# A change to a kernel

A Trainium2 kernel in Tile. Each change is traced through the code before it is run; then its result is given, and at the end why.

## The inputs

From the reference program:

~~~python
D_MODEL = 1024
BATCH = 1
SEQ = 1024
DEPTH = 2
SB_HEADS = 8
SB_HEAD_DIM = 64
SB_WIDTH = SB_HEADS * SB_HEAD_DIM
RET_HEADS = 4
RET_HEAD_DIM = 128
RET_WIDTH = RET_HEADS * RET_HEAD_DIM
EVEN_IN = 3 * SB_WIDTH + 4 * RET_WIDTH
GLA_HEADS = 4
GLA_DK = 128
GLA_DV = 256
GLA_K_WIDTH = GLA_HEADS * GLA_DK
GLA_V_WIDTH = GLA_HEADS * GLA_DV
GLA_GATE_RANK = 16
GLA_GATE_TAU = 16.0
ODD_IN = 2 * GLA_K_WIDTH + 2 * GLA_V_WIDTH + GLA_GATE_RANK
D_FF = 2816
CONV_WIDTH = 3
Q_BLOCK = 128
RET_CHUNK = 128
GLA_CHUNK = 64
ROPE_BASE = 10000.0
EPS = 1e-6
N_EVEN = (DEPTH + 1) // 2
N_ODD = DEPTH // 2
kernel_name = "hybrid_stickbreak_retention_gla_convffn"
_drawn_inputs = setup_inputs
def setup_inputs(seed: int = 0) -> dict:
    key = jax.random.key(seed)
    ks = jax.random.split(key, 20)
    f32 = jnp.float32
    def nrm(k, shape, scale):
        return jax.random.normal(k, shape, f32) * scale
    return {
        'x': nrm(ks[0], (BATCH, SEQ, D_MODEL), 1.0),
        'mix_norm_g': 1.0 + nrm(ks[1], (DEPTH, D_MODEL), 0.02),
        'even_w_in': nrm(ks[2], (N_EVEN, D_MODEL, EVEN_IN), D_MODEL ** -0.5),
        'sb_q_gain': 1.0 + nrm(ks[3], (N_EVEN, SB_HEAD_DIM), 0.02),
        'sb_k_gain': 1.0 + nrm(ks[4], (N_EVEN, SB_HEAD_DIM), 0.02),
        'ret_out_gain': 1.0 + nrm(ks[5], (N_EVEN, RET_HEAD_DIM), 0.02),
        'even_w_out': nrm(ks[6], (N_EVEN, SB_WIDTH + RET_WIDTH, D_MODEL), (SB_WIDTH + RET_WIDTH) ** -0.5),
        'odd_w_in': nrm(ks[7], (N_ODD, D_MODEL, ODD_IN), D_MODEL ** -0.5),
        'gla_w_alpha': nrm(ks[8], (N_ODD, GLA_GATE_RANK, GLA_K_WIDTH), GLA_GATE_RANK ** -0.5),
        'gla_b_alpha': nrm(ks[9], (N_ODD, GLA_K_WIDTH), 0.1),
        'gla_out_gain': 1.0 + nrm(ks[10], (N_ODD, GLA_DV), 0.02),
        'odd_w_out': nrm(ks[11], (N_ODD, GLA_V_WIDTH, D_MODEL), GLA_V_WIDTH ** -0.5),
        'ffn_norm_g': 1.0 + nrm(ks[12], (DEPTH, D_MODEL), 0.02),
        'ffn_w_up': nrm(ks[13], (DEPTH, D_MODEL, 2 * D_FF), D_MODEL ** -0.5),
        'ffn_conv_w': nrm(ks[14], (DEPTH, CONV_WIDTH, D_FF), CONV_WIDTH ** -0.5),
        'ffn_conv_b': nrm(ks[15], (DEPTH, D_FF), 0.01),
        'ffn_w_down': nrm(ks[16], (DEPTH, D_FF, D_MODEL), D_FF ** -0.5),
    }
def setup_inputs(seed=0):
    import zlib
    import numpy as np
    out = dict(_drawn_inputs(seed))
    spreads = {}
    factors = {'sb_q_gain': 8.0,
     'sb_k_gain': 8.0,
     'ret_out_gain': 4.598,
     'gla_b_alpha': 2.909,
     'gla_out_gain': 6.198,
     'ffn_norm_g': 2.784,
     'ffn_conv_b': 7.837}
    for name, (base, spread) in spreads.items():
        noise = np.random.default_rng([zlib.crc32(name.encode()), seed]).standard_normal(out[name].shape)
        drawn = base * np.exp(spread * noise) if base else spread * noise
        out[name] = __import__('jax').numpy.asarray(drawn.astype(out[name].dtype))
    for name, factor in factors.items():
        out[name] = (out[name] * factor).astype(out[name].dtype)
    return out
~~~

## The kernel

This version passes the check below. Parts that the changes do not touch are left out, as marked.

~~~python
import contextlib
import functools
import itertools
import numpy as np
import concourse.bass as bass
import concourse.tile as tile
from concourse import mybir
F32 = mybir.dt.float32
F32R = mybir.dt.float32r
BF16 = mybir.dt.bfloat16
AF = mybir.ActivationFunctionType
ALU = mybir.AluOpType
PSUM = bass.MemoryType.PSUM
P = 128
T = 1024
D = 1024
NC = 8
NF = 22
EPS = 1e-6
HALVES = (slice(0, 512), slice(512, 1024))
# ... lines 21 to 33 left out
class Trunk:
# ... lines 35 to 39 left out
    def pj(self, name, tag="pj"):
# ... lines 41 to 50 left out
    def load_weight(self, src, cols=D):
        parts = []
        for o in range(0, cols, 512):
            n = min(512, cols - o)
            raw = self.wp.tile([P, 512], F32, tag="wr", name="wr", bufs=6)[:, :n]
            self.nc.sync.dma_start(raw, src[:, o:o + n])
            parts.append(raw)
        return parts
    def operand(self, x, engine=None):
        nc = self.nc
        n = x.shape[1]
        hi = self.wp.tile([P, 512], F32R, tag="wh", name="wh", bufs=6)[:, :n]
        self.last_hi = nc.scalar.copy(hi, x).ins
        lo = self.wp.tile([P, 512], F32R, tag="wl", name="wl", bufs=6)[:, :n]
        self.last_lo = (engine or nc.gpsimd).tensor_tensor(lo, x, hi.bitcast(F32), op=ALU.subtract).ins
        return hi, lo
    def split_weight(self, src, cols=D):
        return [self.operand(raw) for raw in self.load_weight(src, cols)]
    def unit(self, ps, ops, half, c, m=P, last=NC - 1):
# ... lines 70 to 72 left out
        hi, lo = ops[c // per]
# ... lines 74 to 77 left out
    def begin(self, gen):
        if gen is not None:
            wait = next(gen, None)
            if wait is not None:
                self.pending.append([wait, gen])
# ... lines 83 to 92 left out
    def split_parts(self, srcs, ops):
        for raw in [r for src in srcs for r in self.load_weight(src)]:
            ops.append(self.operand(raw, self.split_engine))
            yield
    def work(self, units, then=None):
        for (srcs, body), after in zip(units, [u[0] for u in units[1:]] + [then]):
# ... lines 99 to 107 left out
            for i, _ in enumerate(body(ops)):
# ... lines 109 to 118 left out
    def project(self, src, evac, tag="pj"):
        def body(ops):
            for half in range(2):
                ps = self.pj("pj", tag)
                for c in range(NC):
                    self.unit(ps, ops, half, c)
                    if c == NC - 1:
                        self.begin(evac(half, ps))
                    yield
        return [src], body
    def unit_tok(self, o, ws, tb, c, start):
        nc = self.nc
        hi, lo = ws[c // 2]
        w = slice((c % 2) * 256, (c % 2 + 1) * 256)
        t = slice(tb * P, (tb + 1) * P)
# ... lines 134 to 136 left out
    def project_tok(self, srcs, evac, tags=()):
        def body(ws):
            for tp in range(4):
                ps = self.pj("pv", tags[tp] if tp < len(tags) else "pj")
                for k in range(2):
                    for c in range(NC):
                        self.unit_tok(ps[:, k * 256:(k + 1) * 256], ws, 2 * tp + k, c, c == 0)
                        if k == 1 and c == NC - 1:
                            self.begin(evac(tp, ps))
# ... lines 146 to 158 stand in the diff
        nc.vector.tensor_tensor(lo, x, hi.bitcast(F32), op=ALU.subtract)
        ps = self.stat(name)
        nc.tensor.matmul(ps, self.ones_r, hi, start=True, stop=False)
        nc.tensor.matmul(ps, self.ones_r, lo, start=False, stop=True)
        return ps
    def rsqrt(self, out, mean, tmp, k=1.0):
        nc = self.nc
        nc.scalar.activation(out, mean, AF.Ln, scale=k, bias=self.eps)
        self.last_exp = nc.scalar.activation(out, out, AF.Exp, scale=-0.5).ins
        nc.vector.scalar_tensor_tensor(tmp, mean, EPS / k, out, op0=ALU.add, op1=ALU.mult)
        nc.vector.scalar_tensor_tensor(tmp, tmp, -0.5 * k, out, op0=ALU.mult, op1=ALU.mult)
# ... lines 170 to 175 stand in the diff
    def square_sum(self, h, on_pool=False, add_on_pool=False, halves=(0, 1)):
        nc = self.nc
        add = (nc.gpsimd if add_on_pool else nc.vector).tensor_tensor
        for i in halves:
            s, ssum = HALVES[i], self.ssum[i]
            if self.first_sq[i]:
                nc.scalar.activation(ssum, h[:, s], AF.Square)
                self.first_sq[i] = False
                continue
            if self.ntmp is None:
                sq = self.np_.tile([P, 512], F32, tag=self.ntag, name="nsq", bufs=self.nbufs)
# ... lines 187 to 193 left out
            add(ssum, ssum, sq, op=ALU.add)
    def norm_chunk(self, c, h, gi):
# ... lines 196 to 199 left out
        hi, lo = [self.xs.tile([P, T], F32R, tag="xs", name=n, bufs=16) for n in ("xhi", "xlo")]
        for s in HALVES if c == 0 else (slice(0, T),):
            nc.scalar.activation(hi[:, s], h[:, s], AF.Copy, scale=g)
            nc.vector.scalar_tensor_tensor(lo[:, s], h[:, s], g, hi[:, s].bitcast(F32), op0=ALU.mult, op1=ALU.subtract)
        self.xhi.append(hi)
        self.xlo.append(lo)
    def norm_half(self, c, h, gi, half):
# ... lines 207 to 211 left out
        nc.scalar.activation(self.xhi[c][:, s], h[:, s], AF.Copy, scale=g)
        nc.vector.scalar_tensor_tensor(self.xlo[c][:, s], h[:, s], g, self.xhi[c][:, s].bitcast(F32),
                                       op0=ALU.mult, op1=ALU.subtract)
        self.square_sum(h, add_on_pool=True, halves=(half,))
    def norm_end(self, tok):
        nc = self.nc
# ... lines 218 to 224 stand in the diff
            ps = self.stat("pt")
            for tb in range(NC):
                nc.tensor.matmul(ps[:, tb:tb + 1], self.ssum[tb // 4][:, tb % 4 * P:(tb % 4 + 1) * P],
                                 self.ones_d[:, 0:1], start=True, stop=True)
            self.rstd_tok = self.cp.tile([P, NC], F32, tag="rstdt", name="rstdt", bufs=1)
            tmp = self.np_.tile([P, NC], F32, tag="ntmpt", name="ntmpt", bufs=1)
            self.rsqrt(self.rstd_tok, ps[:, :NC], tmp)
    def out_left(self, wsrc, d, get, engine, early):
        nc = self.nc
        raw = {}
        def load(k):
            unit, o = {"11": (d, 0), "12": (d, 512), "21": (d + 4, 0), "22": (d + 4, 512)}[k]
            raw[k] = get(k) if k in ("21", "22") else self.wp.tile([P, 512], F32, tag="wr", name="wr", bufs=6)
            nc.sync.dma_start(raw[k], wsrc[unit][:, o:o + 512])
        def operand(k):
            return self.operand(raw[k], engine)
        def add(o, a, b, op=ALU.subtract):
            nc.gpsimd.tensor_tensor(raw[o], raw[a], raw[b], op=op)
        def sums():
            load("21")
            load("22")
            raw["s2"] = get("s2")
# ... lines 247 to 268 left out
    def out_lefts(self, wsrc, ds, n, engine=None, early=False):
        def get(i):
            def f(k):
                if i == 0 and k != "s2" and engine is None and not early:
                    return self.wp.tile([P, 512], F32, tag="wr", name="wr", bufs=6)
                return self.lg.tile([P, 512], F32, tag="glo" if k == "22" or (i == 0 and k == "21") else "ghi",
                                    name="wr", bufs=3)
            return f
        ops = [self.out_left(wsrc, d, get(i), engine, early) for i, d in enumerate(ds)]
# ... lines 278 to 282 left out
    def out_sum(self, cat, k, c, engine):
# ... lines 284 to 290 left out
        engine.tensor_tensor(o, a, b, op=ALU.subtract)
    def out_hi(self, cat, k, c):
# ... lines 293 to 296 left out
        return self.nc.scalar.copy(self.right[c][k][0], b).ins
    def out_lo(self, cat, k, c, engine):
        i, j = c, c + 4
        b = cat[i if k in (1, 5, 7) else j][:, HALVES[k in (3, 5, 6)]]
        hi, lo = self.right[c][k]
        return engine.tensor_tensor(lo, b, hi.bitcast(F32), op=ALU.subtract).ins
# ... lines 303 to 312 left out
    def out_first(self, cat, res, norm, mm, gate):
# ... lines 314 to 317 left out
        self.slot = {(c, k): o + c for k, o in ((7, 0), (5, 4), (4, 8), (1, 12), (2, 16), (3, 20), (6, 24))
                     for c in range(4)}
# ... lines 320 to 326 left out
        group = self.out_group((0, 1), self.lefts, self.h, res, True)
        H = functools.partial(self.out_hi, cat)
        L = functools.partial(self.out_lo, cat)
        with tc.manual_schedule(engines=self.MANUAL):
            for c in range(4):
                sm(5, c, g)
            next(norm)
            next(norm)
# ... lines 335 to 338 left out
            next(norm)
            for c in range(4):
                L(1, c, g if c == 3 else v)
            for _ in norm:
# ... lines 343 to 346 left out
            next(group)
# ... lines 348 to 365 left out
        return group
    def out_group(self, ds, ops, h, res, part, cs=range(4)):
# ... lines 368 to 370 left out
        begin = {}
# ... lines 372 to 386 left out
        def sums(block, bank, end):
            for p, d in enumerate(ds):
                d, s = d + (4 if block[0] == "2" else 0), HALVES[block[1] == "2"]
                if (block, p) not in begin:
                    begin[block, p] = h[d][:, s] if not part else \
                        self.rr.tile([P, 512], F32, tag="rr", name="rr", bufs=8)
                    nc.sync.dma_start(begin[block, p], res[d][:, s])
                x = begin[block, p]
# ... lines 395 to 417 left out
    def sb_qk(self, pool, begin=None):
# ... lines 419 to 422 left out
        def split(st, s, ts, key):
# ... lines 424 to 427 left out
            for hd in range(2):
# ... lines 429 to 431 left out
                nc.vector.scalar_tensor_tensor(low, st[own], gain[own], t.bitcast(F32), op0=ALU.mult, op1=ALU.subtract)
# ... lines 433 to 435 left out
        def evac(tp, ps):
            if begin and tp > 1:
                e = [begin() for _ in range(2)]
            else:
                e = [pool.tile([P, 512], F32, tag=t, name=t, bufs=2) for t in ("e0", "e1")]
            es[tp] = e[0]
            rt = self.rstd_tok[:, 2 * tp:2 * tp + 2]
            for j in range(2):
                js = slice(j * 256, (j + 1) * 256)
                nc.scalar.activation(e[1][:, js], ps[:, js], AF.Square, scale=rt[:, j:j + 1])
            r = pool.tile([P, 8], F32, tag="r8", name="r8", bufs=4)
            nc.vector.tensor_reduce(r, e[1].rearrange("p (a b) -> p a b", b=64), axis=mybir.AxisListType.X, op=ALU.add)
            rt = rt.unsqueeze(2).broadcast_to([P, 2, 4])
            if begin:
                nc.vector.tensor_scalar(r, r, 1.0 / 64, None, op0=ALU.mult)
                m, r = r, pool.tile([P, 8], F32, tag="r9", name="r9", bufs=4)
                self.rsqrt(r, m, m)
                nc.vector.tensor_tensor(r.rearrange("p (a b) -> p a b", b=4), r.rearrange("p (a b) -> p a b", b=4), rt, op=ALU.mult)
                yield 1
            else:
                nc.vector.tensor_scalar(r, r, 1.0 / 64, EPS, op0=ALU.mult, op1=ALU.add)
                nc.gpsimd.tensor_tensor(r, r, self.mhalf.broadcast_to([P, 8]), op=ALU.pow)
                r3 = r.rearrange("p (a b) -> p a b", b=4)
                nc.gpsimd.tensor_tensor(r3, r3, rt, op=ALU.mult)
                yield W1
            nc.vector.tensor_tensor(e[0].rearrange("p (a b) -> p a b", b=64), ps.rearrange("p (a b) -> p a b", b=64),
                                    r.unsqueeze(2).broadcast_to([P, 8, 64]), op=ALU.mult)
            if tp % 2 == 0:
                return
            s = HALVES[tp // 2]
            yield W2
            for i, ts in enumerate((q, k)):
                st = self.stat("st")
                for j in range(4):
                    o = j % 2 * 256 + i * P
                    nc.tensor.transpose(st[:, j * P:(j + 1) * P], es[tp - 1 + j // 2][:, o:o + P], self.ident)
                split(st, s, ts, i)
                yield W3
        return q, k, evac
    def sb_attend(self, q, k, v, vc, cat, pool):
# ... lines 476 to 502 left out
        def back(w, qb, hd, b, e, end):
            n = e - b
            tp = self.psum.tile([P, 512], F32, tag="T", name="T", bufs=2)
            for j in range(n // P):
                js = slice(j * P, (j + 1) * P)
                nc.tensor.transpose(tp[:, js], w[:, js], self.ident)
            wt = pool.tile([P, 512], F32, tag="wt", name="wt", bufs=2)
            (nc.vector.tensor_copy if hd else nc.scalar.copy)(wt[:, :n], tp[:, :n])
# ... lines 511 to 536 left out
    def ret_rope(self, src, pool):
        nc = self.nc
        rot = self.lp.tile([P, T], F32, tag="L", name="rot", bufs=10)
        def evac(half, ps):
            s = HALVES[half]
            t = pool.tile([P, 512], F32, tag="e0", name="e0", bufs=2)
            u = pool.tile([P, 512], F32, tag="e1", name="e1", bufs=2)
            nc.vector.tensor_tensor(t, ps, self.cos[:, s], op=ALU.mult)
            nc.vector.tensor_tensor(u[0:64], ps[64:128], self.sin[64:128, s], op=ALU.mult)
            nc.vector.tensor_tensor(u[64:128], ps[0:64], self.sin[0:64, s], op=ALU.mult)
            nc.gpsimd.tensor_tensor(rot[:, s], t, u, op=ALU.add)
        return rot, self.project(src, evac)
    def ret_attend(self, h, q, k, v, vc, cat, pool, com):
# ... lines 550 to 554 left out
        for s in HALVES:
            tp = self.psum.tile([P, 512], F32, tag="T", name="kzT", bufs=2)
            for j in range(4):
                o = s.start + j * P
                nc.tensor.transpose(tp[:, j * P:(j + 1) * P], k[:, o:o + P], self.ident)
            nc.scalar.activation(kz[:, s], tp, AF.Copy, scale=zeta)
            yield 1
        state = None
        for half, s in enumerate(HALVES):
            sc = self.psum.tile([P, 512], F32, tag="T", name="sc", bufs=2)
# ... lines 565 to 599 left out
            def norm(s=s, sq=sq, o=o, last=(h == 3 and half == 1)):
                hi = com.tile([P, 512], F32R, tag="e0", name="e4h", bufs=2) if last else \
                    pool.tile([P, 512], F32R, tag="e4", name="e4h", bufs=1)
                lo = pool.tile([P, 512], F32R, tag="e2", name="e6", bufs=1)
                nc.scalar.copy(hi, sq)
                nc.vector.tensor_tensor(lo, sq, hi.bitcast(F32), op=ALU.subtract)
                yield 2
                ps = self.stat("rs")
                nc.tensor.matmul(ps, self.ones_r, hi, start=True, stop=False)
                nc.tensor.matmul(ps, self.ones_r, lo, start=False, stop=True)
                yield 1
                e = pool.tile([P, 512], F32, tag="e4", name="e4", bufs=1)
                ex = self.epsxi[:, h * P:(h + 1) * P].unsqueeze(1).broadcast_to([P, 4, P])
                nc.vector.scalar_tensor_tensor(sq.rearrange("p (a b) -> p a b", b=P),
                                               ps.rearrange("p (a b) -> p a b", b=P), 8.0, ex,
                                               op0=ALU.mult, op1=ALU.add)
                nc.scalar.activation(e, sq, AF.Ln)
                nc.scalar.activation(e, e, AF.Exp, scale=-0.5)
                yield 2
                nc.vector.tensor_tensor(sq, sq, e, op=ALU.mult)
                nc.vector.scalar_tensor_tensor(sq, sq, -0.5, e, op0=ALU.mult, op1=ALU.mult)
                nc.vector.tensor_tensor(o, o, e, op=ALU.mult)
                if h == 3:
                    nc.vector.scalar_tensor_tensor(cat[:, s], sq, 1.5, o, op0=ALU.add, op1=ALU.mult)
                else:
                    nc.vector.scalar_tensor_tensor(o, sq, 1.5, o, op0=ALU.add, op1=ALU.mult)
                    nc.gpsimd.tensor_tensor(cat[:, s], cat[:, s], o, op=ALU.mult)
            if h == 3 and half == 1:
                self.last_norm = norm()
            else:
                self.begin(norm())
    def gate_products(self):
        ps = [self.pj("pj") for _ in range(2)]
# ... lines 633 to 642 left out
    def gate(self, cat, res, pool, ps, mm):
        nc, norm = self.nc, self.last_norm
        self.lefts = self.out_lefts(self.a["wo_e"], (0, 1), 2)
        u = [None, None]
        def evac(half, step):
            s = HALVES[half]
            if step == 0:
                t = pool.tile([P, 512], F32, tag="e0", name="e0", bufs=2)
                nc.vector.tensor_tensor(t, ps[half], self.rstd[:, s], op=ALU.mult)
                u[half] = t
                i = nc.scalar.activation(t, t, AF.Silu)
                if half == 1:
                    with self.tc.issue_after(i.ins):
                        nc.scalar.preload_act_table_set("natural_log_exp_and_others")
                return i.ins
            else:
                return nc.vector.tensor_tensor(cat[7][:, s], cat[7][:, s], u[half], op=ALU.mult).ins
        return self.out_first(cat, res, norm, mm, evac)
    def mixer_constants(self, pool, even=True):
# ... lines 662 to 664 left out
        self.zeros = pool.tile([P, 1], F32, name="zeros")
        self.ident_bf = pool.tile([P, P], BF16, name="ident_bf")
        self.mneg = pool.tile([P, P], BF16, name="mneg")
        neg = self.wp.tile([P, 512], F32, tag="wr", name="neg", bufs=6)[:, :P]
        nc.sync.dma_start(neg, a["con"][:, 2 * P:])
        nc.vector.tensor_copy(self.ident_bf, self.ident)
# ... lines 671 to 677 stand in the diff
        def values(com, u, tags=()):
            v = com.tile([P, NC, 256], F32, tag="v", name="v", bufs=2)
            def evac(tp, ps):
                for tb in (2 * tp, 2 * tp + 1):
                    nc.scalar.activation(v[:, tb, :], ps[:, tb % 2 * 256:(tb % 2 + 1) * 256], AF.Copy,
                                         scale=self.rstd_tok[:, tb:tb + 1])
            return v, self.project_tok([a["we_v"][u, 0], a["we_v"][u, 1]], evac, tags)
        with tc.tile_pool(name="lp", bufs=1, reuse_waits="tile") as self.lp, \
                tc.tile_pool(name="com", bufs=1, reuse_waits="tile") as com:
            self.mixer_constants(com)
            with tc.tile_pool(name="sb", bufs=1, reuse_waits="tile") as pool:
                def qk(p):
                    free = iter(("w", "wt", "w", "wt"))
                    def begin():
                        t = next(free)
# ... lines 693 to 699 stand in the diff
                    def evac(half, ps):
                        c = cat[4 + h][:, HALVES[half]]
                        nc.vector.tensor_tensor(c, ps, self.rstd[:, HALVES[half]], op=ALU.mult)
                        t = com.tile([P, 512], F32, tag="e1", name="sg", bufs=2)
                        self.gate_sig = nc.scalar.activation(t, c, AF.Sigmoid).ins
                        nc.gpsimd.tensor_tensor(c, c, t, op=ALU.mult)
                    return self.project(a["we_t"][8 + h], evac)
# ... lines 707 to 719 left out
                ROT(nc).tensor_tensor(self.cos, self.cos, self.rstd, op=ALU.mult)
                ROT(nc).tensor_tensor(self.sin, self.sin, self.rstd, op=ALU.mult)
# ... lines 722 to 742 left out
            with tc.tile_pool(name="ret", bufs=1, reuse_waits="tile") as pool:
# ... lines 744 to 767 left out
                group = self.gate(cat, res, com, ps, mm)
        return cat, group
# ... lines 770 to 779 left out
    def direct(self, c, k, x, g):
        nc = self.nc
        hi, lo = self.right[c][k] = self.op(self.slot[c, k])
        nc.scalar.activation(hi, x, AF.Copy, scale=g)
        nc.vector.scalar_tensor_tensor(lo, x, g, hi.bitcast(F32), op0=ALU.mult, op1=ALU.subtract)
    def gla_split(self, k, c, x, engine):
        nc = self.nc
        hi, lo = self.right[c][k] = self.op(self.slot[c, k])
        i = nc.scalar.copy(hi, x)
        engine.tensor_tensor(lo, x, hi.bitcast(F32), op=ALU.subtract)
        return i.ins
    def gla_mixed(self, cs, h, keep=()):
# ... lines 792 to 794 left out
        for i, c in enumerate(cs):
            ga, gb = [self.gains[:, 2 * NC + d:2 * NC + d + 1] for d in (c, c + 4)]
            x, y, z = h[c][:, t1], keep[i] if keep else h[c][:, t2], h[c + 4][:, t2]
            t[c] = x, y, z
            nc.vector.tensor_scalar(x, x, ga, None, op0=ALU.mult)
            nc.vector.scalar_tensor_tensor(y, h[c][:, t2], ga, x, op0=ALU.mult, op1=ALU.subtract)
            nc.vector.scalar_tensor_tensor(z, z, gb, y, op0=ALU.mult, op1=ALU.subtract)
            t2_hi = self.t2_hi = self.gla_split(6, c, z, nc.vector)
        yield
        for c in cs:
            x, y, z = t[c]
            nc.vector.tensor_tensor(x, z, x, op=ALU.subtract)
# ... lines 807 to 810 left out
        for c in cs:
            z, w = t[c][2], h[c + 4][:, t1]
            gb = self.gains[:, 2 * NC + c + 4:2 * NC + c + 5]
            nc.vector.scalar_tensor_tensor(w, w, gb, z, op0=ALU.mult, op1=ALU.subtract)
            self.gla_split(4, c, w, nc.vector)
    def pair_raw(self, u, v):
        raw = {}
        for k, src, s in (("11", u, 0), ("21", v, 0), ("22", v, 1), ("12", u, 1)):
            raw[k] = self.load_weight(src[:, s * 512:(s + 1) * 512], 512)[0]
        return raw
    def project_pair(self, u, v, fin, pool, s2, ahead=False):
# ... lines 822 to 830 left out
                banks[bank] = self.psum.tile([P, 512], F32, tag="T" if bank == "z" else "pj", name="pp", bufs=2)
# ... lines 832 to 843 left out
        nc.scalar.copy(p, product("x", 1))
# ... lines 845 to 847 left out
        nc.scalar.copy(p2, product("x", 6))
        yield
        nc.scalar.copy(p7, product("z", 7))
# ... lines 851 to 857 left out
    def value_operands(self, hp, s):
# ... lines 859 to 861 left out
        raw = {}
        for k, src in (("11", u[0]), ("21", v[0]), ("22", v[1]), ("12", u[1])):
            raw[k] = self.load_weight(src[:, cs], 512)[0]
        return self.up_operands(raw, self.wp.tile([P, 512], F32, tag="wr", name="ws", bufs=6))
    def gla_values(self, s, ops, vt):
# ... lines 867 to 884 left out
        def out(bank, t, cols, first=False):
            for i in range(4):
# ... lines 887 to 889 left out
                if first and s == 0:
                    nc.scalar.copy(o, ps)
# ... lines 892 to 913 left out
    def gla_decay(self, h, ga, pool, fac):
# ... lines 915 to 917 left out
        for s in HALVES:
            ps = self.stat("al", ("st", "O")[s.start > 0])
            nc.tensor.matmul(ps, self.walpha[:, h * P:(h + 1) * P], ga[:, s], start=True, stop=True)
# ... lines 921 to 925 left out
            nc.vector.tensor_tensor(sp, l, sp, op=ALU.subtract)
            nc.vector.tensor_tensor_scan(sp, self.reset, sp, 0.0, op0=ALU.mult, op1=ALU.add)
        sp3 = ek.rearrange("p (a b) -> p a b", b=P)
        nc.vector.tensor_tensor(fac[:, :7], sp3[:, :7, 127], sp3[:, :7, 63], op=ALU.subtract)
# ... lines 930 to 933 left out
        nc.vector.tensor_tensor(sp3, sp3, mid.unsqueeze(2).broadcast_to([P, NC, P]), op=ALU.subtract)
        nc.scalar.activation(eq, ek, AF.Exp, scale=-1.0 / 16)
        nc.scalar.activation(ek, ek, AF.Exp, scale=1.0 / 16)
        nc.vector.tensor_tensor(eq, eq, self.rstd, op=ALU.mult)
        nc.gpsimd.tensor_tensor(ek, ek, self.rstd2, op=ALU.mult)
# ... lines 939 to 949 left out
    def gla_gates(self, h, o, pool, s2, later=None):
        nc = self.nc
        def fin(block, x):
# ... lines 953 to 955 left out
            nc.vector.tensor_tensor(t, x, self.rstd[:, s], op=ALU.mult)
# ... lines 957 to 966 left out
    def gla_attend(self, h, q, k, v, fac, pool):
# ... lines 968 to 970 left out
        cat = [self.ap.tile([P, T], F32, tag="ac", name="go", bufs=8) for _ in range(2)]
        for s in HALVES:
            tp = self.psum.tile([P, 512], F32, tag="z", name="gkT", bufs=2)
            for j in range(4):
                o = s.start + j * P
                nc.tensor.transpose(tp[:, j * P:(j + 1) * P], k[:, o:o + P], self.ident)
            nc.scalar.copy(kt[:, s], tp)
        state = None
        for half, s in enumerate(HALVES):
            sc = self.psum.tile([P, 512], F32, tag="T", name="gsc", bufs=2)
# ... lines 981 to 1024 left out
    def odd_mixer(self, start, dec, outs, res):
        nc, tc, a = self.nc, self.tc, self.a
        def pool(name, side="left"):
            return tc.alloc_tile_pool(name=name, bufs=1, side=side, reuse_waits="tile")
        h, first, mixed, keep = start
        def decay_input():
            raw = self.load_weight(a["wod_a"], P)[0].rearrange("p (c m) -> p c m", m=16)
            w = self.wp.tile([P, 512], F32R, tag="wh", name="wa", bufs=6)[:, :256]
            w3 = w.rearrange("p (c m) -> p c m", m=32)
# ... lines 1034 to 1040 stand in the diff
                    c += 4 * (k in (2, 3))
                    nc.tensor.matmul(o[:32], w[:, c * 32:c * 32 + 32], hi, start=(first and c % 4 == 0), stop=False,
                                     skip_group_check=True)
                    nc.tensor.matmul(o[:16], w[:, c * 32:c * 32 + 16], lo, start=False, stop=(last and c % 4 == 3),
                                     skip_group_check=True)
            add(ps[0], 1, True, True)
            nc.scalar.copy(t, ps[0][:32])
            add(ps[1], 2, True, True)
            add(ps[0], 5, False, False)
# ... lines 1050 to 1056 stand in the diff
        for _ in self.gla_values(0, first, v[0]):
            pass
        t2_hi = self.t2_hi
        for i, (x, half) in enumerate(self.late):
            with self.tc.issue_after(t2_hi) if i > 1 else contextlib.nullcontext():
                self.square_sum(x, add_on_pool=False, halves=(half,))
        self.norm_end(False)
        keep.release()
        self.np_.release()
        ops = self.value_operands(0, 1)
        ops = itertools.chain([next(ops) for _ in range(1)], ops)
        p1 = pool("gla1")
        fac = [p1.tile([P, NC], F32, name=f"fac{h}") for h in range(4)]
        self.mixer_constants(p1, False)
        for _ in self.gla_mixed((2, 3), h):
            pass
# ... lines 1073 to 1087 stand in the diff
            e[h] = self.gla_decay(h, ga, dp, fac[h])
            if h > 0:
                for i, t in enumerate(e[h]):
                    nc.sync.dma_start(dec[2 * h - 2 + i], t)
# ... lines 1092 to 1100 stand in the diff
        step(7)
        self.gla_qk(0, *e[0], p1, s2())
        decay(3)
        dp.release()
        p2 = pool("gla2")
        later = []
        for h in range(4):
            if h > 0:
                e[h] = [self.ap.tile([P, T], F32, tag="ac", name="e", bufs=8) for _ in range(2)]
                for i, t in enumerate(e[h]):
# ... lines 1111 to 1128 left out
        cat = []
# ... lines 1130 to 1135 left out
        old, self.slot = self.right, dict(zip([(c, k) for k in (1, 2, 3, 6, 7, 5, 4) for c in range(4)], free))
# ... lines 1137 to 1139 left out
        hi, lo = functools.partial(self.out_hi, cat), functools.partial(self.out_lo, cat)
# ... lines 1141 to 1154 left out
        group = self.out_group((0, 1), [itertools.chain(iter(m), o) for m, o in zip(self.made, self.lefts)],
                               self.h, res, True, (0, 1, 3, 2))
        with tc.manual_schedule(engines=self.MANUAL):
# ... lines 1158 to 1195 left out
            next(group)
# ... lines 1197 to 1203 left out
            next(group)
# ... lines 1205 to 1224 left out
            next(group)
# ... lines 1226 to 1232 left out
            next(group)
# ... lines 1234 to 1237 left out
            for _ in group:
# ... lines 1239 to 1241 left out
    def ffn_direct(self, c, k, h, gi):
# ... lines 1243 to 1245 left out
        hi, lo = self.right[c][k] = self.op(self.slot[c, k])
        nc.scalar.activation(hi, h[d][:, s], AF.Copy, scale=g)
        nc.vector.scalar_tensor_tensor(lo, h[d][:, s], g, hi.bitcast(F32), op0=ALU.mult, op1=ALU.subtract)
    def ffn_mixed(self, cs, h, gi, tmp):
# ... lines 1250 to 1253 left out
        def split(c, k, x, engine):
            hi, lo = self.right[c][k] = self.op(self.slot[c, k])
            i = nc.scalar.copy(hi, x)
            j = engine.tensor_tensor(lo, x, hi.bitcast(F32), op=ALU.subtract)
            return i.ins, j.ins
        for c in cs:
            ga, gb = [self.gains[:, gi * NC + d:gi * NC + d + 1] for d in (c, c + 4)]
            x, y, z = t[c] = tmp(c)
            v.tensor_scalar(x, h[c][:, t1], ga, None, op0=ALU.mult)
            v.scalar_tensor_tensor(y, h[c][:, t2], ga, x, op0=ALU.mult, op1=ALU.subtract)
            v.scalar_tensor_tensor(z, h[c + 4][:, t2], gb, y, op0=ALU.mult, op1=ALU.subtract)
            split(c, 6, z, v)
        for c in cs:
            x, y, z = t[c]
            v.tensor_tensor(x, z, x, op=ALU.subtract)
# ... lines 1269 to 1271 left out
        for c in cs:
            z = t[c][2]
            gb = self.gains[:, gi * NC + c + 4:gi * NC + c + 5]
            v.scalar_tensor_tensor(z, h[c + 4][:, t1], gb, z, op0=ALU.mult, op1=ALU.subtract)
            last = split(c, 4, z, v)
        return last
    def up_weights(self, layer, j):
        a = self.a
        raw = {}
        for k, unit, s in (("11", j, 0), ("21", NF + j, 0), ("22", NF + j, 1), ("12", j, 1)):
            raw[k] = self.load_weight(a["wup"][layer, unit][:, s * 512:(s + 1) * 512], 512)[0]
        return raw
    def up_operands(self, raw, s2):
        g = self.nc.gpsimd.tensor_tensor
        a11, a12, a21, a22 = [raw[k] for k in ("11", "12", "21", "22")]
        yield self.operand(a11)
        yield self.operand(a12)
        g(a21, a11, a21, op=ALU.subtract)
        g(s2, a22, a21, op=ALU.subtract)
# ... lines 1291 to 1295 left out
        g(a12, a12, s2, op=ALU.subtract)
        yield self.operand(a12)
    def ffn_up(self, layer, j, pools, gout, stores, first=None, mid=None, stats=None):
# ... lines 1299 to 1331 left out
        nc.scalar.copy(p, x)
# ... lines 1333 to 1337 left out
        nc.scalar.copy(p2, product("x", 6))
        nc.scalar.copy(p7, product("z", 7))
# ... lines 1340 to 1345 left out
        ev(u[:, 2:514], u[:, 2:514], self.rstd[:, t1], ALU.mult)
        ev(u[:, 514:], product("x", 3), self.rstd[:, t2], ALU.mult)
# ... lines 1348 to 1351 left out
        ev(uc, uc, self.rstd, ALU.mult)
# ... lines 1353 to 1358 left out
    def load_a(self, g, k, m):
# ... lines 1360 to 1363 left out
        if k in ("11", "12"):
            t = self.wp.tile([P, 512], F32, tag="wr", name="wr", bufs=6)
# ... lines 1366 to 1369 left out
    def load_b(self, g, k, m):
# ... lines 1371 to 1374 left out
        if k in ("11", "21"):
            t = self.lg.tile([P, 512], F32, tag={"11": "ghi", "21": "glo"}[k], name="gb", bufs=3)
# ... lines 1377 to 1380 left out
    def mix_a(self, g, k, m):
        tt = self.nc.gpsimd.tensor_tensor
        a11, a21, a22 = [self.da[g, m, i] for i in ("11", "21", "22")]
        if k == 1:
            tt(a21, a11, a21, op=ALU.subtract)
        else:
            s2 = self.da[g, m, "s2"] = self.da.get((g, m, "s2")) or self.stage_a(g, m, "s2")
            tt(s2, a22, a21, op=ALU.subtract)
    def mix_b(self, g, m):
# ... lines 1390 to 1393 left out
        tt(b12, b22, b12, op=ALU.subtract)
        tt(t2, b12, b11, op=ALU.add)
    def prep_a(self, g, k, m):
# ... lines 1397 to 1402 left out
        elif k == 3:
            tt(a12, a12, s2, op=ALU.subtract)
# ... lines 1405 to 1409 left out
    def prep_b(self, g, k, m):
# ... lines 1411 to 1415 left out
        if k == 5:
            tt(b11, b22, t2, op=ALU.subtract)
        elif k == 4:
            tt(b21, b21, t2, op=ALU.subtract)
        x = {1: b11, 2: b21, 6: t2, 7: b12, 5: b11, 4: b21, 3: b22}[k]
        hi, lo = self.op(self.dslot[m, k])
        nc.scalar.copy(hi, x)
        tt(lo, x, hi.bitcast(F32), op=ALU.subtract)
# ... lines 1424 to 1428 left out
    def ffn_down(self, h, after, before_last):
# ... lines 1430 to 1455 left out
        for i, (g, k) in enumerate(steps):
# ... lines 1457 to 1475 left out
    def layer(self, cat, group, wout, res, gi, layer, after, final, gsp):
# ... lines 1477 to 1484 left out
        if not final:
# ... lines 1486 to 1492 left out
            with contextlib.ExitStack() as st:
                for i in self.after:
                    st.enter_context(tc.issue_after(i))
                for k in (None, 7, 5, 4):
                    if k is not None:
                        self.out_right(cat, k, range(4))
                    next(group, None)
        begin = self.last_sum
        for _ in self.out_group((2, 3), self.out_lefts(wout, (2, 3), 0, nc.vector), h, res, False):
# ... lines 1502 to 1504 left out
        self.slot = dict(zip([(c, k) for c in range(2) for k in (1, 2, 3, 6, 7, 5, 4)] +
                             [(c, k) for k in (1, 3, 2, 6, 7, 5, 4) for c in (2, 3)], free))
# ... lines 1507 to 1511 left out
        self.norm_begin(self.lg, 3, ("glo", "glo", "glo"))
        t = wk[1].tile([P, T], F32, tag="uc", name="nsq", bufs=1)
        self.ntmp = [t[:, s] for s in HALVES] + [self.lg.tile([P, 512], F32, tag="glo", name="nsq", bufs=3)]
        def tmp(c):
            if c < 3:
                return [self.lg.tile([P, 512], F32, tag="ghi", name="bt", bufs=3) for _ in range(3)]
            u, v = [wk[1].tile([P, T], F32, tag="g", name="bt", bufs=2) for _ in range(2)]
            return u[:, :512], u[:, 512:], v[:, :512]
        for c in range(2):
            with tc.issue_after(begin):
# ... lines 1522 to 1535 left out
        first = [ops, mid, lambda: self.norm_end(False)]
# ... lines 1537 to 1585 left out
        def before_last():
            if not final:
# ... lines 1588 to 1593 left out
                self.norm_begin(self.lg, 3, ("ghi", "ghi", "glo"))
# ... lines 1595 to 1608 left out
        mixed = self.gla_mixed((0, 1), h, [self.lg.tile([P, 512], F32, tag="ghi", name="y", bufs=3),
# ... lines 1610 to 1612 left out
    def run(self):
        nc, tc, a = self.nc, self.tc, self.a
        with tc.tile_pool(name="cp", bufs=1) as self.cp, \
                tc.tile_pool(name="ap", bufs=1) as self.ap, \
                tc.tile_pool(name="wp", bufs=1) as self.wp, \
                tc.tile_pool(name="dp", bufs=1, space=bass.MemoryType.DRAM) as dp:
            self.psum = tc.alloc_tile_pool(name="psm", bufs=1, space=PSUM)
# ... lines 1620 to 1626 left out
            ps = self.psum.tile([P, 512], F32, tag="T", name="warm", bufs=2)
            for _ in range(WARM):
                nc.tensor.matmul(ps[:, :P], warm, warm, start=True, stop=True)
            wpre = []
            h = []
            for c in range(NC):
                t = self.ap.tile([P, T], F32, tag="ac", name="x", bufs=8)
                if c == 0:
                    wraw = self.load_weight(a["we_v"][4, 0][:, :512], 512)
                    wpre.append(self.operand(wraw[0], nc.vector))
# ... lines 1637 to 1642 left out
                if c == 1:
                    wpre.append(self.operand(wraw[0]))
                if c == 3:
                    wpre += self.split_weight(a["we_v"][4, 1])
            self.ones_r = cp.tile([P, P], F32R, name="ones_d")
            self.ones_d = self.ones_r.bitcast(F32)
            ones = self.wp.tile([P, 512], F32, tag="wr", name="ones", bufs=6)[:, :P]
            nc.vector.memset(ones, 1.0 / 1024)
            nc.vector.tensor_copy(self.ones_r, ones)
# ... lines 1652 to 1661 left out
            nc.vector.tensor_scalar(self.cols[:, 0:1], self.cols[:, 0:1], 0.125, None, op0=ALU.mult)
            spill = [dp.tile([P, T], F32, name=f"spill{c}") for c in range(NC)]
            with tc.tile_pool(name="nrm0", bufs=1, reuse_waits="tile") as np_:
                self.norm_begin(np_, 4)
                for c in range(NC + LAG):
                    if c < NC:
                        self.norm_chunk(c, h[c], 0)
# ... lines 1669 to 1677 stand in the diff
                self.gla_block(d, HALVES.index(s), h[d])
            def after1(d, s, h):
                nc.sync.dma_start(self.out[d * P:(d + 1) * P, s], h[d][:, s])
            start = self.layer(cat, group, a["wo_e"], res, 1, 0, after0, False, gsp)
            dec = [dp.tile([P, T], F32, name=f"dec{i}") for i in range(6)]
            outs = [dp.tile([P, T], F32, name=f"outs{i}") for i in range(6)]
# ... lines 1684 to 1686 left out
def _units(w, m):
    k, n = w.shape
    return np.ascontiguousarray(
        w.reshape(NC, P, n // m, m).transpose(2, 1, 0, 3).reshape(n // m, P, NC * m))
def _units_tok(w):
    k, n = w.shape
    return np.ascontiguousarray(
        w.reshape(2, 4, P, n // 256, 256).transpose(3, 0, 2, 1, 4).reshape(n // 256, 2, P, 1024))
def _constants():
    con = np.zeros((P, 3 * P), np.float32)
    j = np.arange(P)[:, None]
    i = np.arange(P)[None, :]
    con[:, :P] = j == i
    con[:, P:2 * P] = i >= j
    con[:, 2 * P:] = np.where(i >= j, -2.0 ** 100, 0.0)
    inv = np.float32(10000.0) ** (-np.arange(64, dtype=np.float32) / np.float32(64))
    ang = (np.arange(T, dtype=np.float32)[None, :] * inv.astype(np.float32)[:, None]).astype(np.float32)
    cos, sin = np.cos(ang.astype(np.float64)), np.sin(ang.astype(np.float64))
    rope = np.stack([np.concatenate([cos, cos]), np.concatenate([sin, -sin])]).astype(np.float32)
    lg = np.log1p(-np.exp2(-5.0 - np.arange(4)))
    pos = np.arange(P)
    zeta = np.exp(lg[:, None] * (127 - pos)) * 128.0 ** -0.5
    dcol = np.exp(-lg[:, None] * (pos + 1)) * 128.0 ** -0.5
    epsxi = EPS * np.exp(-2 * lg[:, None] * (pos + 1))
    epsxi = np.broadcast_to(epsxi.reshape(1, 512), (P, 512))
    return (con, rope, zeta.T.astype(np.float32), dcol.T.astype(np.float32),
            np.ascontiguousarray(epsxi.astype(np.float32)))
def _layout(i):
    f = {k: np.asarray(v) for k, v in i.items()}
# ... lines 1716 to 1718 left out
    cols = np.zeros((P, 24), np.float32)
# ... lines 1720 to 1726 left out
    gains = np.stack([f["mix_norm_g"][0], f["ffn_norm_g"][0], f["mix_norm_g"][1], f["ffn_norm_g"][1]])
    conv = np.concatenate([f["ffn_conv_w"], f["ffn_conv_b"][:, None, :]], axis=1)
    return {
        "xT": np.ascontiguousarray(f["x"][0].T).reshape(NC, P, T),
        "gains": np.ascontiguousarray(gains.reshape(4, NC, P).transpose(2, 0, 1).reshape(P, 32)),
        "cols": cols,
# ... lines 1733 to 1739 stand in the diff
        "wo_e": _units(f["even_w_out"][0], P),
        "wod_t": _units(np.concatenate([wo[:, 0:1024], wo[:, 2048:3072]], axis=1), P),
        "wod_v": _units_tok(wo[:, 1024:2048]),
        "wod_a": _units(wo[:, 3072:3088], 16)[0],
        "wo_o": _units(f["odd_w_out"][0], P),
        "wup": np.stack([_units(f["ffn_w_up"][l], P) for l in range(2)]),
        "wdn": f["ffn_w_down"].reshape(2, NF, P, D),
    }
def kernel(**inputs):
# ... lines 1749 to 1758 left out
    return np.ascontiguousarray(r.results[0]["out_0_dram"].T)[None]
~~~

## The check

Each version is built for the chip and then run in the instruction-level simulator with its race detector on. The run must end, and the outputs must be finite and agree with the reference within bounds. A version can fail by a data race, a semaphore race, a deadlock, NaN or inf, wrong values, a read of memory that it has not written, or a refusal by the build. The simulator fills memory that was never written with NaN and refuses most reads of bytes that still belong to an earlier tile. Tile gives a tile its slot at its first write; tiles of one tag take their slots in the order in which the code first writes them, while other ready work may be reordered; a deadlock over slots is found when the kernel is built.

## Change 1, to the kernel above

~~~diff
--- before.py
+++ after.py
@@ -146,13 +146,14 @@
                         if c % 2:
                             yield
         return srcs, body
-    def project_tok_chunks(self, ws, evac):
+    def project_tok_chunks(self, ws, norm):
         pss = [self.psum.tile([P, 512], F32, tag=t, name="pv", bufs=2) for t in ("pj", "pj", "z", "z")]
         for c in range(NC):
             for tb in range(NC):
                 self.unit_tok(pss[tb // 2][:, tb % 2 * 256:(tb % 2 + 1) * 256], ws, tb, c, c == 0 and tb % 2 == 0)
-        for tp, ps in enumerate(pss):
-            self.begin(evac(tp, ps))
+                if c == NC - 1 and tb == 4:
+                    norm()
+        return pss
     def mean(self, name, x, hi, lo):
         nc = self.nc
         nc.scalar.copy(hi, x)
@@ -170,6 +171,7 @@
         nc.vector.scalar_tensor_tensor(out, tmp, 1.5, out, op0=ALU.add, op1=ALU.mult)
     def norm_begin(self, pool, bufs=1, tags=("ssum0", "ssum1", "nsq")):
         self.np_, self.nbufs, self.ntag, self.ntmp = pool, bufs, tags[2], None
+        self.lotag = "ghi" if tags[0] == "glo" else "glo"
         self.ssum = [pool.tile([P, 512], F32, tag=t, name="ssum", bufs=bufs if tags[0] == tags[1] else 1)
                      for t in tags[:2]]
         self.first_sq = [True, True]
@@ -218,7 +220,15 @@
         self.rstd = self.cp.tile([P, T], F32, tag="rstd", name="rstd", bufs=1)
         for s, ssum, tag in zip(HALVES, self.ssum, ("st", "O")):
             ps = self.stat("pn", tag)
-            nc.tensor.matmul(ps, self.ones_d, ssum, start=True, stop=True)
+            if tok:
+                nc.tensor.matmul(ps, self.ones_d, ssum, start=True, stop=True)
+            else:
+                hi = self.np_.tile([P, 512], F32R, tag="glo", name="shi", bufs=3)
+                lo = self.np_.tile([P, 512], F32R, tag=self.lotag, name="slo", bufs=3)
+                nc.scalar.copy(hi, ssum)
+                nc.vector.tensor_tensor(lo, ssum, hi.bitcast(F32), op=ALU.subtract)
+                nc.tensor.matmul(ps, self.ones_r, hi, start=True, stop=False)
+                nc.tensor.matmul(ps, self.ones_r, lo, start=False, stop=True)
             tmp = self.np_.tile([P, 512], F32, tag=self.ntag, name="ntmp", bufs=self.nbufs)
             self.rsqrt(self.rstd[:, s], ps, tmp)
         if tok:
@@ -671,7 +681,7 @@
         nc.vector.tensor_copy(self.mneg, neg)
         nc.vector.memset(self.zeros, 0.0)
         self.zeros = self.zeros.broadcast_to([P, 512])
-    def even_mixer(self, wpre, res):
+    def even_mixer(self, pss, res):
         nc, tc, a = self.nc, self.tc, self.a
         self.pending, self.ahead, self.split_engine = [], None, None
         cat = [self.ap.tile([P, T], F32, tag="ac", name="cat", bufs=8) for _ in range(NC)]
@@ -693,7 +703,8 @@
                         return pool.tile([P, 512], F32, tag=t, name=t, bufs=3 if t == "w" else 2)
                     q, k, evac = self.sb_qk(com, begin if p == 0 else None)
                     if p == 0:
-                        self.project_tok_chunks(wpre, evac)
+                        for tp, ps in enumerate(pss):
+                            self.begin(evac(tp, ps))
                         return q, k
                     return q, k, self.project_tok([a["we_v"][4 + p, 0], a["we_v"][4 + p, 1]], evac)
                 def raw_gate(h):
@@ -1034,7 +1045,7 @@
             nc.scalar.copy(w3[:, :, :16], raw)
             nc.gpsimd.tensor_tensor(w3[:, :, 16:], raw, w3[:, :, :16].bitcast(F32), op=ALU.subtract)
             ps = [self.pj("pa") for _ in range(2)]
-            t = self.wp.tile([P, 512], F32, tag="wr", name="t", bufs=6)[:32]
+            t = self.rstd2[:32, :512]
             def add(o, k, first, last):
                 for c in range(4):
                     hi, lo = self.right[c][k]
@@ -1050,7 +1061,11 @@
             add(ps[0], 3, False, True)
             nc.vector.tensor_tensor(t, ps[1][:32], t, op=ALU.add)
             for x, s in zip((t, ps[0][:32]), HALVES):
-                nc.vector.tensor_tensor(ga[:, s], x, self.rstd[:32, s], op=ALU.mult)
+                raw = dp.tile([32, 512], F32, tag="gr", name="gr", bufs=1)
+                nc.vector.tensor_tensor(raw, x, self.rstd[:32, s], op=ALU.mult)
+                nc.scalar.copy(ga[:32, s], raw)
+                nc.scalar.copy(ga[64:, s], raw)
+                nc.vector.tensor_tensor(ga[32:64, s], raw, ga[:32, s].bitcast(F32), op=ALU.subtract)
         v = [self.vp.tile([P, NC, 512], F32, tag="v", name="gv", bufs=1)]
         for _ in mixed:
             pass
@@ -1073,15 +1088,18 @@
         def s2():
             return p1.tile([P, 512], F32, tag="s2", name="s2", bufs=1)
         dp = pool("dec")
-        ga = dp.tile([32, T], F32, tag="ga", name="ga")
-        self.walpha = dp.tile([32, 512], F32, name="walpha")
-        nc.sync.dma_start(self.walpha, a["walpha"])
+        ga = dp.tile([96, T], F32R, tag="ga", name="ga")
+        self.walpha = dp.tile([96, 512], F32R, name="walpha")
+        raw = dp.tile([96, 512], F32, tag="gr", name="walpha", bufs=1)
+        nc.sync.dma_start(raw, a["walpha"])
+        nc.scalar.copy(self.walpha, raw)
+        nc.gpsimd.tensor_tensor(self.walpha[64:], raw[64:], self.walpha[64:].bitcast(F32), op=ALU.subtract)
         self.reset = dp.tile([P, 512], BF16, name="reset")
         nc.vector.memset(self.reset, 1.0)
         nc.vector.memset(self.reset.rearrange("p (a b) -> p a b", b=P)[:, :, 0:1], 0.0)
         self.rstd2 = dp.tile([P, T], F32, name="rstd2")
+        decay_input()
         nc.vector.tensor_tensor(self.rstd2, self.rstd, self.rstd, op=ALU.mult)
-        decay_input()
         work = self.gla_values(1, ops, v[0])
         e = [None] * 4
         def decay(h):
@@ -1092,9 +1110,9 @@
         def step(n):
             for _ in itertools.islice(work, n):
                 pass
-        step(2)
+        step(3)
         decay(0)
-        step(2)
+        step(4)
         decay(1)
         step(2)
         decay(2)
@@ -1669,9 +1687,9 @@
                     if c >= LAG:
                         d = c - LAG
                         self.square_sum(h[d], on_pool=d in SQP, add_on_pool=d in ADP)
-                self.norm_end(True)
+                pss = self.project_tok_chunks(wpre, lambda: self.norm_end(True))
             res = [a["xT"][c] for c in range(NC)]
-            cat, group = self.even_mixer(wpre, res)
+            cat, group = self.even_mixer(pss, res)
             gsp = [dp.tile([P, T], F32, name=f"g{j}") for j in range(NF)]
             def after0(d, s, h):
                 nc.sync.dma_start(spill[d][:, s], h[d][:, s])
@@ -1733,7 +1751,7 @@
         "con": con,
         "rope": rope,
         "epsxi": epsxi,
-        "walpha": np.concatenate([f["gla_w_alpha"][0]] * 2),
+        "walpha": np.concatenate([f["gla_w_alpha"][0]] * 6),
         "conv": np.ascontiguousarray(conv.reshape(2, 4, NF, P).transpose(0, 3, 2, 1).reshape(2, P, NF * 4)),
         "we_t": _units(np.concatenate([we[:, 1536:2560], we[:, 3072:3584]], axis=1), P),
         "we_v": _units_tok(np.concatenate([we[:, 1024:1536], we[:, 2560:3072], we[:, :1024].reshape(D, 2, 4, P).transpose(0, 2, 1, 3).reshape(D, 1024)], axis=1)),
~~~

### Trace

1. Hunks in order.
 - `project_tok_chunks(self, ws, norm)`: runs `norm()` once, after `c == 7, tb == 4`, and returns `pss` (PSUM tags pj, pj, z, z) without starting the evacuations.
 - `norm_begin`: new string `self.lotag`.
 - `norm_end`: for `tok` false, `ssum` is split into `hi` (tag glo) and `lo` (tag `lotag`), both F32R, with two matmuls into the stat bank.
 - `even_mixer(self, pss, res)` and `qk`: take ready banks and begin the four evacuations.
 - `decay_input`: `t` becomes `self.rstd2[:32, :512]`; `ga` is filled as three 32-row blocks through `raw` (tag gr).
 - `dec` pool: `ga` and `walpha` become 96-row F32R, a gr tile is added, and `decay_input()` moves before the `rstd2` product.
 - `step` counts 3, 4, 2, 7 replace 2, 2, 2, 7.
 - `run`: the projection moves into the `nrm0` block.
 - `_layout`: walpha repeated 6 times.

2. Projection order. At `c = 0`, `tb = 0, 2, 4, 6` pass a true start flag, one for each of the four 512-column banks. A middle trip `c = 3` accumulates. At `c = 7`, `tb = 0..4` finish, the norm's matmuls enter, then `tb = 5, 6, 7` follow. Does a norm matmul clear bits in an open group? The Trainium skill's PSUM page says that a first matmul clears the whole 2 KiB bank on the quadrants it writes. The norm writes `("st", "O")` and `self.stat("pt")`, not pj or z, so the open groups of `pss[2]` and `pss[3]` keep their bits.

3. Are the operands there? `wpre` holds one entry from `c == 0`, one from `c == 1` and two from `split_weight` over 1024 columns: four, and `ws[c // 2]` reaches index 3. All eight `xhi`/`xlo` are appended in the loop that ends before the call. `norm_end(True)` reads `ssum` after the last `square_sum` and lies inside the `nrm0` context, so its tiles are live.

4. Could PE lock? The "pt" matmuls may wait for the st bank of the first "pn", which is read by `rsqrt` on ScalarE and VectorE. Those need only the earlier "pn" matmul, not `tb = 5..7`. No circle. `rstd_tok` is written in program order before any `evac` generator starts, since `self.begin(evac(tp, ps))` is now in `qk(0)`, after `self.pending` is set to `[]` at the top of `even_mixer`.

5. `norm_end(False)`, FFN case: tags `("glo", "glo", "glo")`, so `lotag` is "ghi". The three glo slots carry `ssum0`, `ssum1` and the third `ntmp` tile "nsq". Can `hi` get a slot while it must read `ssum0`? Slots come from a free pool, and "nsq" is done after the last `add(ssum, ssum, sq, ...)`, so `hi0` takes its slot. `ssum0` is free after the copy and the subtract; `tmp0` takes that. `hi1` takes the slot of `hi0` after its matmuls, while `ssum1` is still held. `tmp1` then follows. At no moment are more than three live: `ssum1`, `tmp0`, `hi1` is the peak.

6. `lo` in ghi, the same case: could "bt" tiles still be held? `tmp(c)` for `c < 3` takes all three ghi slots. The printed `ffn_mixed` ends in `return last` and is a plain function as far as printed, so every accessor of a trio is issued within one call. The trio lies wholly before or after `norm_end`; neither order needs `lo` and the trio at once. The call point inside `ffn_up` is left out.

7. `norm_end(False)` in `odd_mixer`: tags `("ghi", "ghi", "glo")`, `lotag` "glo". Here `hi0`, `lo0`, `tmp0` fill three glo slots. `tmp0` is first written by `rsqrt`, after both matmuls; `hi1` and `lo1` take the slots of `hi0` and `lo0`. The late squares precede. `np_.release()` comes after. Values: 1/1024 is exact, and `hi + lo` reproduces `ssum` to the split's precision.

8. Weights. `gla_w_alpha[0]` is [16, 512]; six copies make [96, 512], matching the DMA. `nc.scalar.copy(self.walpha, raw)` gives rounded W on all rows; GpSimd then overwrites rows 64..95 with W minus rounded W, elementwise in place on its own partitions, both inputs at partition 64. It reads what ScalarE wrote, tracked by Tile through the same tile.

9. `ga`. Rows 0..31 rounded, 32..63 remainder, 64..95 rounded. Product: hi·Whi + lo·Whi + hi·Wlo. Each 32-row block still has its rows 0..15 and 16..31 sharing the same weight rows, as two copies per block, so the old sum of the weight's hi and lo parts remains. Only lo·Wlo is missing, a second-order term.

10. Legality. `nc.scalar.copy(ga[64:, s], raw)` moves 32 partitions from 0 to 64, whole quadrants. `tensor_tensor(ga[32:64, s], raw, ga[:32, s]...)` has both SBUF inputs in quadrant 0, so the VectorE page's two-quadrant hang does not apply. `tensor_tensor(raw, x, self.rstd[:32, s])` has at most one PSUM input. The decay matmul contracts 96 rows, starting at partition 0, with both operands F32R and every row written; a 32-row boundary holds. The Trainium skill does not say that 96 is refused.

11. `gr`, one slot of 2048 bytes: walpha's raw, then the two halves. The first half's write waits for the ScalarE copy and the GpSimd subtract, neither of which needs `ga`. The second half waits for the three readers of the first. No circle. The name `raw` in `decay_input` is first the loaded weight, last used by the `w3` subtract before rebinding.

12. `t` inside `rstd2`: `nc.scalar.copy(t, ps[0][:32])` writes it, the add and the first `raw` read it, then the full `rstd2` product overwrites all 128 rows. This is a write after read inside one tile, ordered by Tile. `self.rstd2` is bound before the call, and its first reader as a real value, `gla_decay`, comes later with `decay(0)`.

13. Steps: 16 advances instead of 13 through `islice`, which stops quietly at the generator's end. `decay` uses st and O; the generator's inner lines are left out. More advances can only consume `gla_values` earlier.

14. Space: one tag adds 2 KiB per partition in `dec`; `ga` and `walpha` keep their bytes per partition. The total cannot be formed from the printed lines.

15. Forecast. No fault follows from the printed code. The riskiest access is `hi` in glo while both `ssum` tiles are held; it closes with the last `add(ssum, ssum, sq, op=ALU.add)` freeing the third slot. What remains is space in `dec` and the unseen position of the norm in `ffn_up`. A pass is expected.

Verdict before the run: it passes the check (chance of passing: 81 in 100).

### Result

The version passed the check.

## Why change 1 passed

A near version deadlocked:

~~~text
DeadlockException: Deadlock detected!
Tile gr_12452 (needed by I-12453, InstTensorTensor from kernel.py::1054) is waiting for a slot of tag 'gr' (without tag= or offset=, a tile's tag is its name) of pool 'dec' (bufs=1); all of that tag's slots are held by t_12417.
Tile pp_12814 (needed by I-12815, InstMatmult from kernel.py::836) is waiting for a slot of tag 'pj' of pool 'psm' (bufs=2); all of that tag's slots are held by pa_12415, pp_12796.
[cut]
~~~

From that version to this one (the hunks that bear on the fault; 7 others are left out):

~~~diff
--- before.py
+++ after.py
@@ -1035,5 +1046,5 @@
             nc.gpsimd.tensor_tensor(w3[:, :, 16:], raw, w3[:, :, :16].bitcast(F32), op=ALU.subtract)
             ps = [self.pj("pa") for _ in range(2)]
-            t = dp.tile([32, 512], F32, tag="gr", name="t", bufs=1)
+            t = self.rstd2[:32, :512]
             def add(o, k, first, last):
                 for c in range(4):
@@ -1088,6 +1099,6 @@
         nc.vector.memset(self.reset.rearrange("p (a b) -> p a b", b=P)[:, :, 0:1], 0.0)
         self.rstd2 = dp.tile([P, T], F32, name="rstd2")
+        decay_input()
         nc.vector.tensor_tensor(self.rstd2, self.rstd, self.rstd, op=ALU.mult)
-        decay_input()
         work = self.gla_values(1, ops, v[0])
         e = [None] * 4
~~~

The easiest place to break is `decay_input`, which works with the single slot of tag `gr` (`bufs=1`). The result `t` is still to be read by `nc.vector.tensor_tensor(raw, x, self.rstd[:32, s], op=ALU.mult)` when that instruction first writes the `gr` tile.

In the near version `t` was itself a `gr` tile. The multiply needed the slot that `t` held, and `t` could be released only after the multiply had read it. The message names this pair: `gr_12452`, needed by an `InstTensorTensor`, waits while the slot is held by `t_12417`. The `pj` line is likely a consequence: `pa_12415` cannot be freed while the loop, whose second trip reads `ps[0][:32]`, is stuck.

Here `t = self.rstd2[:32, :512]` takes no `gr` slot. For the `gr` slot the first multiply waits only for the readers of the `walpha` staging tile, and the second only for the two copies and the subtract of the first half. The alias is sound because `decay_input()` now precedes the product that fills `self.rstd2`, so the full write follows the last read of `t`.

The rule on slots comes from the message: an instruction cannot get a slot held by a tile it must still read. The passing kernel had `t` in tag `wr` with six buffers and no `gr` tile.

The trace in hindsight. The forecast was right. Steps 11 and 12 decided it: the first followed the `gr` tile from the `walpha` staging through both halves, and the second placed `t` in `rstd2` with the product after its last read. The slot needs in those steps agree with the code, and the advances recount to 3 + 4 + 2 + 7 = 16 against 13. Step 15 named the glo slots as riskiest, while the near run broke at `gr`. Steps 6 and 13 leaned on left-out lines, and step 14 formed no total; the result settles the call point in `ffn_up`, the step counts and the space for this build and simulator run. The 96-row F32R matmul on a chip: not run.

To carry over. When a change adds a staging tile to a one-buffer tag, check that no instruction which first writes a tile of that tag also reads an earlier tile of it. When scratch is moved into a later-filled tile, check that the fill comes after the scratch's last reader.
